# A change to a kernel

A Trainium2 kernel in Tile for eight cores. Each change is traced through the code before it is run; then its result is given, and at the end why.

## The inputs

From the reference program:

~~~python
D_MODEL = 1024
BATCH = 1
SEQ = 2048
DEPTH = 1
N_MIXERS = 4
MIXER_WIDTH = D_MODEL // 4
D_MIX = N_MIXERS * MIXER_WIDTH
SGU_HEADS = 4
SGU_CHUNK = 128
S5_GROUP = 16
S5_GROUPS = MIXER_WIDTH // S5_GROUP
S5_STATE = 64
S5_DT_MIN = 1e-3
S5_DT_MAX = 1e-1
LRU_HEADS = 4
LRU_CONV = 4
LRU_C = 8.0
FOX_HEADS = 4
FOX_HEAD_DIM = MIXER_WIDTH // FOX_HEADS
ATTN_BLOCK = 128
D_FF = 4 * D_MODEL
RMS_EPS = 1e-6
D_IN_PROJ = 8 * MIXER_WIDTH + FOX_HEADS
kernel_name = "hybrid_parallel_heads_sgu_s5_rglru_fox"
_first_inputs = setup_float32
_narrow_inputs = setup_float32
~~~

The reference program's inputs, by name, type and shape, before any split over the cores:

~~~text
x: bfloat16 [1, 2048, 1024]
norm1_g: bfloat16 [1, 1024]
w_in: bfloat16 [1, 1024, 2052]
sgu_norm_g: bfloat16 [1, 256]
sgu_w: bfloat16 [1, 4, 128, 128]
sgu_b: bfloat16 [1, 4, 128]
s5_lambda_re: bfloat16 [1, 16, 64]
s5_lambda_im: bfloat16 [1, 16, 64]
s5_log_dt: bfloat16 [1, 16]
s5_b_re: bfloat16 [1, 16, 64, 16]
s5_b_im: bfloat16 [1, 16, 64, 16]
s5_c_re: bfloat16 [1, 16, 16, 64]
s5_c_im: bfloat16 [1, 16, 16, 64]
s5_d: bfloat16 [1, 256]
s5_glu_w: bfloat16 [1, 256, 256]
s5_glu_b: bfloat16 [1, 256]
lru_conv_w: bfloat16 [1, 4, 256]
lru_conv_b: bfloat16 [1, 256]
lru_wa: bfloat16 [1, 4, 64, 64]
lru_ba: bfloat16 [1, 4, 64]
lru_wx: bfloat16 [1, 4, 64, 64]
lru_bx: bfloat16 [1, 4, 64]
lru_lambda: bfloat16 [1, 256]
fox_fgate_b: bfloat16 [1, 4]
mix_norm_g: bfloat16 [1, 1024]
w_out: bfloat16 [1, 1024, 1024]
norm2_g: bfloat16 [1, 1024]
w_mlp_in: bfloat16 [1, 1024, 4096]
w_mlp_out: bfloat16 [1, 4096, 1024]
final_g: bfloat16 [1024]
~~~

## The kernel

This version passes the check below. Parts that the changes do not touch are left out, as marked.

~~~python
import numpy as np
import ml_dtypes
import concourse.bass as bass
from concourse import mybir
BF = mybir.dt.bfloat16
F32 = mybir.dt.float32
AF = mybir.ActivationFunctionType
ALU = mybir.AluOpType
AX = mybir.AxisListType
EIGHT = ("core_a", "core_b", "hbm")
G8 = [list(range(8))]
EPS = 1e-6
NEG = -1.0e30
TWO_PI = 6.2831850
ONE2 = float(np.uint32(0x3F803F80).view(np.float32))
# ... lines 16 to 27 left out
def _tables():
    bf = ml_dtypes.bfloat16
    ident = np.eye(128, dtype=np.float32).astype(bf)
# ... lines 31 to 43 left out
    grid = np.concatenate([np.arange(17), 16 * np.arange(128)]).astype(np.float32)
    grid = np.broadcast_to(grid, (128, 145)).copy()
    return ident, onehot, masks.astype(bf), grid
def kernel(tc, ins, outs):
    nc = tc.nc
    V, S, T, P, SY = nc.vector, nc.scalar, nc.tensor, nc.gpsimd, nc.sync
# ... lines 50 to 56 left out
    with es:
# ... lines 58 to 60 left out
        sb = mixs.enter_context(tc.sbuf_pool(name="mix", bufs=1))
# ... lines 62 to 66 left out
        def mm(shape, dt=F32, name="mm"):
            return psM.tile(shape, dt, name=name, tag="mm")
        def sm(shape, dt=F32, name="sm"):
            return psS.tile(shape, dt, name=name, tag="sm")
# ... lines 71 to 74 left out
        def po_(shape, dt=F32, name="po"):
            return psO.tile(shape, dt, name=name, tag="po")
# ... lines 77 to 92 left out
        xt = pers.tile([128, 2, 1024], BF, name="xt")
        xin = ins["x"][0].rearrange("(b p) d -> b p d", p=128)
        for b in range(2):
            SY.dma_start(xt[:, b, :], xin[b])
        ident = pers.tile([128, 128], BF, name="ident")
        S.dma_start(ident[:], ident_d[:])
        grow = sb.tile([8, 128], BF, name="grow")
        S.dma_start(grow[:], flat(ins["norm1_g"][:]).rearrange("(r f) -> r f", f=128))
        lre = sb.tile([128, 1], BF, name="lre")
        lim = sb.tile([128, 1], BF, name="lim")
        ldt = sb.tile([128, 1], BF, name="ldt")
        for g in range(2):
            SY.dma_start(ldt[64 * g:64 * g + 64, :], ins["s5_log_dt"][0:1, g:g + 1].broadcast_to([64, 1]))
        SY.dma_start(lim[:], flat(ins["s5_lambda_im"][:]).unsqueeze(1))
        SY.dma_start(lre[:], flat(ins["s5_lambda_re"][:]).unsqueeze(1))
        grid = sb.tile([128, 145], F32, name="grid")
        SY.dma_start(grid[:], grid_d[:])
        w_in = ins["w_in"][0].rearrange("(k p) n -> p k n", p=128)
        win = winp.tile([128, 8, 2052], BF, name="win")
        for k4 in range(2):
            paced(win[:, 4 * k4:4 * k4 + 4, 1536:2052], w_in[:, 4 * k4:4 * k4 + 4, 1536:2052])
        bfb = sb.tile([128, 4], BF, name="bfb")
        SY.dma_start(bfb[:], ins["fox_fgate_b"][0:1, :].broadcast_to([128, 4]))
        lamc = sb.tile([128, 2], BF, name="lamc")
        for t in range(2):
            SY.dma_start(lamc[:, t:t + 1], ins["lru_lambda"][0, 128 * t:128 * t + 128].unsqueeze(1))
        paced(win[:, :, 1280:1536], w_in[:, :, 1280:1536], depth=2)
        braw = sb.tile([128, 2, 16], BF, name="braw")
        craw = sb.tile([32, 2, 2, 64], BF, name="craw")
# ... lines 122 to 124 left out
        for j, n in enumerate(("s5_c_re", "s5_c_im")):
            SY.dma_start(craw[:, j], ins[n][0].rearrange("g h p -> (g h) p").unsqueeze(1).broadcast_to([32, 2, 64]))
        SY.dma_start(drow[:], flat(ins["s5_d"][:]).unsqueeze(1))
        paced(win[:, :, 768:1024], w_in[:, :, 768:1024], depth=2)
        pid = SY.partition_id()
        oneh = pers.tile([128, 24], F32, name="oneh")
        SY.dma_start(oneh[:], onehot_d[bass.ds(pid, 1), :].broadcast_to([128, 24]))
        for lo, hi in ((512, 768), (1024, 1280), (0, 256), (256, 512)):
            paced(win[:, :, lo:hi], w_in[:, :, lo:hi], depth=2)
# ... lines 134 to 140 left out
        CW, CB, BA, BX, LAM, MG, N2, SGB = 0, 8, 10, 12, 14, 16, 24, 32
        masks = sb.tile([128, 512], BF, name="masks")
        SY.dma_start(masks[:], masks_d[bass.ds(pid, 1), :, :].rearrange("o p f -> (o p) f"))
        wg = sb.tile([128, 2, 2, 128], BF, name="wg")
        P.memset(wg[:], 0.0)
        for j, n in enumerate(("lru_wa", "lru_wx")):
            for hh in range(2):
                SY.dma_start(wg[64 * hh:64 * hh + 64, j, :, 64 * hh:64 * hh + 64],
# ... lines 149 to 152 left out
        SY.dma_start(sgg[:], ins["sgu_norm_g"][0:1, :].broadcast_to([128, 256]))
# ... lines 154 to 157 left out
        onec = pers.tile([128, 1], F32, name="onec")
        V.memset(onec[:], 1.0)
# ... lines 160 to 162 left out
        V.memset(onesb[:], 1.0)
        onesf = sb.tile([128, 128], F32, name="onesf")
        V.memset(onesf[:], 1.0)
        triu = sb.tile([128, 128], F32, name="triu")
        P.affine_select(triu[:], onesf[:], [[1, 128]], ALU.is_ge, 0.0, base=0, channel_multiplier=-1)
# ... lines 168 to 184 stand in the diff
        P.memset(gt[:], 0.0)
        P.memset(ca[:], 0.0)
        P.memset(wst[:], 0.0)
        bbb = sb.tile([128, 2, 32], BF, name="bbb")
        P.memset(bbb[:], 0.0)
        junk = pers.tile([128, 1024], BF, name="junk")
        junk2 = sb.tile([128, 256], BF, name="junk2")
        hx = sb.tile([128, 2, 1024], BF, name="hx", tag="hx")
        def rstd(ssn, n, name):
            r = sb.tile([128, n], F32, name=name + "_r")
            V.tensor_scalar(r[:], ssn, EPS, None, ALU.add)
            P.tensor_tensor(r[:], r[:], mhalf[:, 0:n], ALU.pow)
            return r
        def f32copy(src, shape, name):
            t = sb.tile(shape, F32, name=name)
            V.tensor_copy(t[:], src)
            return t
        ss1 = sb.tile([128, 2], F32, name="ss1")
# ... lines 203 to 239 stand in the diff
                for k in range(4):
                    kk = half * 4 + k
                    T.transpose(pt[:, k, :], hx[:, b, kk * 128:kk * 128 + 128], ident[:])
                if b == 0:
                    g = g1[:, half * 4:half * 4 + 4].unsqueeze(2).broadcast_to([128, 4, 128])
                    V.tensor_tensor(hT[:, half * 4:half * 4 + 4, b * 128:b * 128 + 128], pt[:], g, ALU.mult)
                else:
# ... lines 247 to 274 stand in the diff
        def proj(lo):
            pk = mm([128, 256], name="pk")
            for k in range(8):
                T.matmul(pk[:], lhsT=win[:, k, lo:lo + 128], rhs=hT[:, k, :], start=k == 0, stop=k == 7)
            return pk
        def do_k(t):
            pk = proj(1536 + 128 * t)
            for hh in range(2):
# ... lines 283 to 294 stand in the diff
                src = pq[64 * hh:64 * hh + 64, :].rearrange("p (b f) -> p b f", b=2)
                if hh == 0:
# ... lines 297 to 308 stand in the diff
        T.matmul(pcum[:, 0, :], lhsT=triu[:], rhs=fsp[:, 0, :], start=True, stop=True)
        T.matmul(pcum[:, 1, :], lhsT=onesf[:], rhs=fsp[:, 0, :], start=True, stop=False)
        T.matmul(pcum[:, 1, :], lhsT=triu[:], rhs=fsp[:, 1, :], start=False, stop=True)
        fcum = sb.tile([128, 3, 4], F32, name="fcum")
        V.tensor_copy(fcum[:], pcum[:])
        fall = sb.tile([128, 8, 4], F32, name="fall")
# ... lines 315 to 321 stand in the diff
        V.tensor_tensor(fac[:, 2:3], ai[:, 1:2], limf[:], ALU.mult)
        V.scalar_tensor_tensor(fac[:, 0:1], nre[:], lref[:], fac[:, 2:3], ALU.mult, ALU.add)
        V.tensor_tensor(fac[:, 3:4], nre[:], limf[:], ALU.mult)
        V.scalar_tensor_tensor(fac[:, 1:2], ai[:, 1:2], lref[:], fac[:, 3:4], ALU.mult, ALU.subtract)
        V.tensor_scalar(fac[:, 0:2], fac[:, 0:2], den[:], None, ALU.mult)
        bb = sb.tile([128, 2, 16], F32, name="bb")
# ... lines 328 to 330 left out
        V.scalar_tensor_tensor(bb[:, 0, :], braw[:, 0, :], fac[:, 0:1], btmp[:, 0, :], ALU.mult, ALU.subtract)
        V.scalar_tensor_tensor(bb[:, 1, :], braw[:, 1, :], fac[:, 0:1], btmp[:, 1, :], ALU.mult, ALU.add)
        def halves():
            for g in range(2):
                yield slice(64 * g, 64 * g + 64), slice(16 * g, 16 * g + 16)
        def cmul(dst, base, n, negate_im, E, tname):
            t = [sb.tile([128, 17, 16], F32, name="cm%d" % j, tag=tname[j]) for j in range(4)]
            arb = ar[:, 0:n].unsqueeze(2).broadcast_to([128, n, 16])
            aib = ai[:, 0:n].unsqueeze(2).broadcast_to([128, n, 16])
            bre = base[:, 0, :].unsqueeze(1).broadcast_to([128, n, 16])
            bim = base[:, 1, :].unsqueeze(1).broadcast_to([128, n, 16])
            E.tensor_tensor(t[0][:, 0:n, :], arb, bre, ALU.mult)
            E.tensor_tensor(t[1][:, 0:n, :], aib, bim, ALU.mult)
            E.tensor_tensor(t[2][:, 0:n, :], arb, bim, ALU.mult)
            E.tensor_tensor(t[3][:, 0:n, :], aib, bre, ALU.mult)
            for pp, cs in halves():
                E.tensor_tensor(dst[pp, 0, 0:n, cs], t[0][pp, 0:n, :], t[1][pp, 0:n, :], ALU.subtract)
                if negate_im:
                    V.scalar_tensor_tensor(dst[pp, 1, 0:n, cs], t[2][pp, 0:n, :], -1.0, t[3][pp, 0:n, :], ALU.mult, ALU.subtract)
# ... lines 350 to 365 stand in the diff
        V.tensor_reduce(foff[:], fmask[:].rearrange("p r h -> p h r"), AX.X, ALU.add)
        ncc = sb.tile([128, 2, 4], F32, name="ncc")
        V.tensor_tensor(ncc[:], fcum[:, 0:2, :], foff[:].unsqueeze(1).broadcast_to([128, 2, 4]), ALU.add)
        c3 = sb.tile([128, 2, 2, 4, 3], BF, name="c3")
        rem1 = sb.tile([128, 2, 4], F32, name="rem1")
        rem2 = sb.tile([128, 2, 4], F32, name="rem2")
        def dup(t):
            return t[:].unsqueeze(2).broadcast_to([128, 2, 2, 4])
# ... lines 374 to 378 left out
        pc3 = po_([24, 2, 128], BF, name="pc3")
        for b in range(2):
            T.transpose(pc3[:, b, :], c3[:, b].rearrange("p a h j -> p (a h j)"), ident[:])
        src_c = sb.tile([24, 256], BF, name="src_c")
        V.tensor_copy(src_c[:], pc3[:].rearrange("p b f -> p (b f)"))
        with tc.collective(replica_groups=G8, shared_outs=[kaug[:], qaug[:], vaug[:]], sems=1, stream="qkv") as cc:
            inc = 0
            inc += cc.remote_dma_broadcast_einops(kaug[0:64], src_k[:].rearrange("p a h f -> p (a h) f"), remote_sem=cc.sems[0], rearrange="R p S f -> S p R f")
            inc += cc.remote_dma_broadcast_einops(vaug[:, :, :, 0:64], src_v[:].rearrange("p a h b c -> p (a h) b c"), remote_sem=cc.sems[0], rearrange="R p S b c -> S p R b c")
# ... lines 388 to 403 stand in the diff
        src_u = sb.tile([32, 8, 256], BF, name="src_u")
        for t in range(2):
            pu = proj(512 + 128 * t)
            for s_ in range(4):
                if s_ % 2 == 0:
                    V.tensor_copy(src_u[:, 4 * t + s_, :], pu[32 * s_:32 * s_ + 32, :])
                else:
                    S.copy(src_u[:, 4 * t + s_, :], pu[32 * s_:32 * s_ + 32, :])
        with tc.collective(replica_groups=G8, shared_outs=[ust[:]], sems=1, stream="u") as cc:
            inc = 0
            for q in range(4):
                inc += cc.remote_dma_broadcast_einops(ust[32 * q:32 * q + 32, q:q + 2048], src_u[:], remote_sem=cc.sems[0], rearrange="R a S f -> S a (R f)")
            cc.wait_inc(cc.sems[0], inc, acquire=[ust[:]])
        pv = po_([128, NV], BF, name="pv")
# ... lines 418 to 424 stand in the diff
            for m in range(4):
                T.transpose(pw[:, m, :], wst[:, c, 12 - 4 * m:16 - 4 * m, :].rearrange("p a b -> p (a b)"), ident[:])
            S.copy(wT[:, c], pw[:])
        drf = f32copy(drow[:], [32, 1], "drf")
        ddiag = sb.tile([32, 32], BF, name="ddiag")
        V.tensor_scalar(ddiag[:], ident[0:32, 0:32], drf[:], None, ALU.mult)
        pg = sm([32, 16, 32], name="pg")
# ... lines 432 to 437 stand in the diff
        hb = sb.tile([128, 4], F32, name="hb")
        V.tensor_scalar(hb[:], vt[:, BA:BA + 4], 0.5, None, ALU.mult)
        cdiag = sb.tile([128, 4, 2, 128], BF, name="cdiag")
        for k in range(4):
            for t in range(2):
                P.tensor_scalar(cdiag[:, k, t, :], ident[:], vt[:, CW + 2 * k + t:CW + 1 + 2 * k + t], 0.0, ALU.mult, ALU.add)
        kf = kaug[:].rearrange("p r f -> p (r f)")
        src_o = sb.tile([128, 8, 64], BF, name="src_o")
        gate = []
        def s_chunk(i, c0):
# ... lines 448 to 451 left out
            T.matmul(ps[:, 0:cw], lhsT=qaug[0:67, i, :], rhs=kf[0:67, c0:c0 + cw], start=True, stop=not last)
            if last:
                T.matmul(ps[:, cw - 256:cw], lhsT=ident[:], rhs=masks[:, 0:256], start=False, stop=True)
            gate.append(V.tensor_reduce(mx[:, i, c0 // 512:c0 // 512 + 1], ps[:, 0:cw], AX.X, ALU.max, negate=True))
        chunks = [(i, c0) for i in range(8) for c0 in range(0, (2 * i + 2) * 128, 512)]
        s_next = iter(chunks)
        def s_steps(n):
            for _ in range(n):
                s_chunk(*next(s_next))
        def attn_shift(i0, n):
            nm = sb.tile([128, n], F32, name="nm%d" % i0)
            V.tensor_reduce(nm[:], mx[:, i0:i0 + n, :], AX.X, ALU.min)
# ... lines 464 to 467 left out
        def attn_shift2(i0, n, mh):
            pm = sm([2, n, 128], BF, name="pm")
            for j in range(n):
                T.transpose(pm[:, j, :], mh[:, j, :], ident[:])
            V.tensor_copy(qaug[96:98, i0:i0 + n, :], pm[:])
        pTs = {}
        def p_st(i, c0):
# ... lines 475 to 479 left out
            for j in range(c0, c0 + cn):
                last = j >= nk - 2
                o = ps[:, (j - c0) * 128:(j - c0) * 128 + 128]
                T.matmul(o, lhsT=kf[0:98, j * 128:j * 128 + 128], rhs=qaug[0:98, i, :], start=True, stop=not last)
                if last:
                    mc = 256 + 128 * (j - nk + 2)
                    T.matmul(o, lhsT=ident[:], rhs=masks[:, mc:mc + 128], start=False, stop=True)
            S.activation(pTs[i][:, c0:c0 + cn, :], ps[:, 0:cn * 128].rearrange("p (j f) -> p j f", f=128), AF.Exp)
# ... lines 488 to 491 left out
        def attn_p(i0, n, fillers=()):
            po = po_([128, 4, 65], name="po")
# ... lines 494 to 509 left out
            V.reciprocal(rs[:], po[:, 0:n, 64])
            V.tensor_tensor(src_o[:, i0:i0 + n, :], po[:, 0:n, 0:64], rs[:].unsqueeze(2).broadcast_to([128, n, 64]), ALU.mult)
        ynT = pers.tile([128, 8, 256], BF, name="ynT")
        gg = sb.tile([128, 2, 256], BF, name="gg")
        ga = sb.tile([128, 2, 512], BF, name="ga")
        def do_gate(t):
            pc = proj(1024 + 128 * t)
            S.activation(gg[:, t, :], pc[:], AF.Gelu_apprx_tanh)
        def do_a(b):
            pa = mm([128, 512], name="pa")
            for k in range(8):
                T.matmul(pa[:], lhsT=hT[:, k, 128 * b:128 * b + 128], rhs=win[:, k, 0:512], start=k == 0, stop=k == 7)
                if k in (3, 7):
                    s_steps(1)
            S.activation(ga[:, b, :], pa[:], AF.Gelu_apprx_tanh)
        def load_weights():
            w_out = ins["w_out"][0].rearrange("(k p) n -> p k n", p=128)
            for k2 in range(4):
                paced(wo[:, 2 * k2:2 * k2 + 2, :], w_out[:, 2 * k2:2 * k2 + 2, :], depth=2, after=gate[0] if k2 == 0 else None)
            for cg in range(16):
                lo = 256 * (cg % 8)
# ... lines 531 to 549 stand in the diff
            for m in range(4):
                T.matmul(pvs[:, c, :], lhsT=wT[:, c, m, :], rhs=ust[:, 4 * m + 3:4 * m + 3 + 16 * 127 + 1:16], start=m == 0, stop=m == 3)
# ... lines 552 to 559 stand in the diff
        V.tensor_tensor(t5[:], vv[:], sinB, ALU.mult)
        V.tensor_tensor(rt[:, 0, :], rt[:, 0, :], t5[:, 1, :], ALU.add)
        V.tensor_tensor(rt[:, 1, :], rt[:, 1, :], t5[:, 0, :], ALU.subtract)
        rs5 = sb.tile([128, 2, 128], F32, name="rs5", tag="ca2")
        for c in range(2):
            V.tensor_tensor_scan(rs5[:, c, :], rho[:], rt[:, c, :], 0.0, ALU.mult, ALU.add)
        V.tensor_tensor(rt[:], rs5[:], cosB, ALU.mult)
# ... lines 567 to 587 stand in the diff
            l = ust[:, 4 * m + 3:4 * m + 3 + 16 * 127 + 1:16]
            T.matmul(pY[:, 4 * m:16, :], lhsT=l, rhs=gt[:, 0:16 - 4 * m, :], start=m == 0, stop=False)
        for c in range(2):
            T.matmul(pY[:], lhsT=s5s[:, c, 0:128], rhs=ca[:, c, 1:17, :], start=False, stop=c == 1)
        ysrc = sb.tile([128, 512], BF, name="ysrc")
        S.activation(ysrc[:], pY[:].rearrange("p i c -> p (i c)"), AF.Gelu_apprx_tanh)
        yrec = sb.tile([128, 2, 8, 32], BF, name="yrec")
        with tc.collective(replica_groups=G8, shared_outs=[yrec[:]], sems=1, stream="yb") as cc:
            inc = 0
            for b in range(2):
# ... lines 598 to 616 stand in the diff
        S.activation(sq[:], tau[:], AF.Sqrt, scale=0.25)
        for t in range(2):
            S.activation(la[:, t, :], tr_[:, t, :], AF.Exp, bias=sp2[:, 2 + t:3 + t], scale=sp2[:, 2 + t:3 + t])
        trt = sb.tile([128, 2], F32, name="trt")
# ... lines 621 to 634 stand in the diff
                V.tensor_copy(lsum[:, 1, t:t + 1], lh[:, t, 255:256])
        lall = sb.tile([128, 8, 4], F32, name="lall")
        def lru_send():
            with tc.collective(replica_groups=G8, shared_outs=[lall[:]], sems=1, stream="lru") as cc:
                inc = cc.remote_dma_broadcast_einops(lall[:], lsum[:].rearrange("p a b -> p (a b)"), remote_sem=cc.sems[0], repeat="R p f -> S p R f")
# ... lines 640 to 648 left out
        one = lambda: s_steps(1)
        attn_p(0, 4, [one, lru_b, one, lru_scan, one, lru_send])
        s_steps(20 - len(gate))
        mh6 = attn_shift(6, 2)
        psg = sm([128, 4, 128], BF, name="psg")
        for h in range(4):
            T.transpose(psg[:, h, :], sgw[:, h, :], ident[:])
        sgT = sb.tile([128, 4, 128], BF, name="sgT")
        S.copy(sgT[:], psg[:])
# ... lines 658 to 664 stand in the diff
        ya = sb.tile([128, 2, 256], BF, name="ya")
        def sgu_v():
            for b in range(2):
                V.scalar_tensor_tensor(vn[:, :, b, :], ga[:, b, 256:512].rearrange("p (h c) -> p h c", h=4), rv[:, b:b + 1],
                                       sgg[:].rearrange("p (h c) -> p h c", h=4), ALU.mult, ALU.mult)
        def sgu_mix():
            px = mm([128, 4, 2, 64], name="px")
            for h in range(4):
                T.matmul(px[:, h], lhsT=sgT[:, h, :], rhs=vn[:, h, :, :], start=True, stop=True)
            for h in range(4):
                V.scalar_tensor_tensor(ya[:, :, 64 * h:64 * h + 64], px[:, h], vt[:, SGB + h:SGB + 1 + h], ga[:, :, 64 * h:64 * h + 64], ALU.add, ALU.mult)
        gst = {}
# ... lines 677 to 683 stand in the diff
            yb = sb.tile([128, 2, 256], BF, name=name + "_yb", tag="g_yb")
            for b in range(2):
                V.tensor_scalar(yb[:, b, :], y[:, b, :], r[:, b:b + 1], amp, ALU.mult, ALU.mult)
            pt = sm([128, 2, 2, 128], BF, name=name + "_pt")
            for b in range(2):
                for t in range(2):
                    T.transpose(pt[:, t, b, :], yb[:, b, 128 * t:128 * t + 128], ident[:])
            for t in range(2):
                g = vt[:, MG + cblk + t:MG + 1 + cblk + t]
# ... lines 693 to 699 left out
        yc = sb.tile([128, 2, 256], F32, name="yc", tag="L0")
        ycb = sb.tile([128, 2, 256], BF, name="ycb")
        s2 = sb.tile([128, 2, 256], BF, name="s2")
        ssc = sb.tile([128, 2], F32, name="ssc")
        rcb = sb.tile([128, 2, 2], BF, name="rcb")
        def lru_fin():
            for t in range(2):
                V.tensor_tensor_scan(lend[:, t, :], lall[:, :, t], lall[:, :, 2 + t], 0.0, ALU.mult, ALU.add)
            for t in range(2):
# ... lines 709 to 723 stand in the diff
            V.tensor_tensor(rcb[:, 1, :], rc[:], rcb[:, 0, :], ALU.subtract)
            pR = sm([128, 256], name="pR")
            for b in range(2):
                for j in range(2):
                    T.matmul(pR[:, 128 * b:128 * b + 128], lhsT=rcb[:, j, b:b + 1].broadcast_to([128, 128]), rhs=ident[:], start=j == 0, stop=j == 1)
            for t in range(2):
                V.scalar_tensor_tensor(ynT[:, 4 + t, :], ycb[:, t, :], vt[:, MG + 4 + t:MG + 5 + t], pR[:], ALU.mult, ALU.mult)
        yrf = yrec[:].rearrange("p b r c -> p b (r c)")
        ybT = sb.tile([128, 2, 2, 128], BF, name="ybT")
        yg = sb.tile([128, 2, 256], F32, name="yg", tag="tau")
        tg = sb.tile([128, 2, 256], F32, name="tg", tag="ix")
        def glu1():
            pyt = sm([128, 2, 2, 128], BF, name="pyt")
# ... lines 737 to 743 stand in the diff
                for t in range(2):
                    T.matmul(pgl[:, b, :], lhsT=ybT[:, b, t, :], rhs=glw[:, t, :], start=t == 0, stop=False)
                T.matmul(pgl[:, b, :], lhsT=onesb[0:1, :], rhs=glb[:], start=False, stop=True)
            S.activation(tg[:], pgl[:], AF.Tanh, scale=0.5)
        def glu3():
            V.scalar_tensor_tensor(yg[:], tg[:], 1.0, yrf, ALU.add, ALU.mult)
# ... lines 750 to 756 left out
        group_out(yg, 2, "gb_", amp=0.5, perm=True)
        x2f = pers.tile([128, 2, 1024], F32, name="x2f")
        x2b = sb.tile([128, 2, 1024], BF, name="x2b", tag="hx")
        h2T = pers.tile([128, 8, 256], BF, name="h2T")
        pws = {}
        for b in range(2):
            for n in range(2):
                pw = (st if b == 0 else pt_)([128, 512], name="pwo")
                cs = slice(512 * n, 512 * n + 512)
                T.matmul(pw[:], lhsT=ident[:], rhs=xt[:, b, cs], start=True, stop=False)
                for k in (0, 1, 4, 5, 2, 3):
                    T.matmul(pw[:], lhsT=ynT[:, k, 128 * b:128 * b + 128], rhs=wo[:, k, cs], start=False, stop=False)
                pws[b, n] = pw
        ssd = sb.tile([128, 2], F32, name="ssd")
        S.activation(junk[:, 0:256], yd[:, 0, :], AF.Square, scale=1.0 / 16, accum_out=ssd[:, 0:1])
        V.scalar_tensor_tensor(junk2[:], yd[:, 1, :], 1.0 / 256, yd[:, 1, :], ALU.mult, ALU.mult, accum_out=ssd[:, 1:2])
        rd = rstd(ssd[:], 2, "rd")
        pdt = sm([128, 2, 2, 128], BF, name="pdt")
# ... lines 775 to 777 left out
        for b in range(2):
            for t in range(2):
                T.transpose(pdt[:, b, t, :], ydn[:, b, 128 * t:128 * t + 128], ident[:])
            for t in range(2):
                g = vt[:, MG + 6 + t:MG + 7 + t]
# ... lines 783 to 786 left out
        for b in range(2):
            for n in range(2):
                pw = pws[b, n]
                cs = slice(512 * n, 512 * n + 512)
                for k in range(6, 8):
                    T.matmul(pw[:], lhsT=ynT[:, k, 128 * b:128 * b + 128], rhs=wo[:, k, cs], start=False, stop=k == 7)
                if n == 0:
                    V.tensor_copy(x2b[:, b, cs], pw[:])
                else:
                    S.copy(x2b[:, b, cs], pw[:])
        for b in range(2):
            for n in range(2):
                pt = (mm if n == 0 else po_)([128, 4, 128], BF, name="pt2")
                for k in range(4):
                    kk = n * 4 + k
                    T.transpose(pt[:, k, :], x2b[:, b, kk * 128:kk * 128 + 128], ident[:])
                if n == 0:
                    g = vt[:, N2 + n * 4:N2 + n * 4 + 4].unsqueeze(2).broadcast_to([128, 4, 128])
                    V.tensor_tensor(h2T[:, n * 4:n * 4 + 4, b * 128:b * 128 + 128], pt[:], g, ALU.mult)
                else:
                    for k in range(4):
                        kk = n * 4 + k
                        S.mul(h2T[:, kk, b * 128:b * 128 + 128], pt[:, k, :], vt[:, N2 + kk:N2 + kk + 1])
# ... lines 810 to 819 left out
        sb = late
        ss2 = sb.tile([128, 2], F32, name="ss2")
        for b in range(2):
            S.activation(junk[:], x2f[:, b, :], AF.Square, scale=1.0 / 32, accum_out=ss2[:, b:b + 1])
        rsq = sb.tile([128, 2], F32, name="rsq")
        V.tensor_scalar(rsq[:], ss2[:], EPS, None, ALU.add)
        V.reciprocal(rsq[:], rsq[:])
# ... lines 827 to 829 left out
        for m in range(32):
            ph = mm([128, 256], name="ph")
# ... lines 832 to 840 left out
        for b in range(2):
# ... lines 842 to 844 left out
            for n in range(2):
                cs = slice(512 * n, 512 * n + 512)
                pm0 = st([128, 512], name="pm0")
                for m in range(32):
                    T.matmul(pm0[:], lhsT=hid[:, m, 128 * b:128 * b + 128], rhs=w2t[m][:, cs], start=m == 0, stop=m == 31)
                V.scalar_tensor_tensor(x3[:, cs], pm0[:], rsq[:, b:b + 1], x2f[:, b, cs], ALU.mult, ALU.add)
                S.activation(junk[:, 0:512], x3[:, cs], AF.Square, scale=1.0 / 32, accum_out=ss3[:, n:n + 1])
                if n == 0:
                    V.tensor_scalar(ss3[:, 0:1], ss3[:, 0:1], EPS, None, ALU.add)
                    V.tensor_tensor(x3[:, cs], x3[:, cs], fgb[:, cs], ALU.mult)
            r3 = sb.tile([128, 1], F32, name="r3%d" % b)
            V.tensor_tensor(r3[:], ss3[:, 0:1], ss3[:, 1:2], ALU.add)
            P.tensor_tensor(r3[:], r3[:], mhalf[:, 0:1], ALU.pow)
# ... lines 858 to 864 left out
~~~

## The check

Each version is built for the chip and then run in the instruction-level simulator with its race detector on. The run must end, and the outputs must be finite and agree with the reference within bounds. A version can fail by a data race, a semaphore race, a deadlock, NaN or inf, wrong values, a read of memory that it has not written, or a refusal by the build. The simulator fills memory that was never written with NaN and refuses most reads of bytes that still belong to an earlier tile. Tile gives a tile its slot at its first write; tiles of one tag take their slots in the order in which the code first writes them, while other ready work may be reordered; a deadlock over slots is found when the kernel is built. The race detector takes semaphore waits and drains, with what follows from them, as order. Queue order serves between TensorE's matmuls and transposes, except in the row-tile case below; on another engine it does not order a compute instruction's write after an earlier compute instruction's read, whatever the distance. It also counts as data races, when nothing orders them, two engines on one PSUM bank and 32-partition quadrant, reads included; two matmuls from different row tiles of one tiling mode into one bank and quadrant; and two Pool instructions in which different Q7 cores both read or both write the same 16 partitions, the cores being counted from each operand's start partition. A wait on an engine's compute instruction covers its earlier compute instructions. Most reads of SBUF or PSUM bytes last written under another tensor's name are refused, padding included.

## Change 1, to the kernel above

~~~diff
--- before.py
+++ after.py
@@ -168,17 +168,10 @@
         kaug = sb.tile([98, 8, 256], BF, name="kaug")
         qaug = sb.tile([98, 8, 128], BF, name="qaug")
         vaug = sb.tile([128, 8, 2, 80], BF, name="vaug")
-        V.memset(kaug[64:96, :, :].rearrange("p r f -> p (r f)").bitcast(F32), 0.0)
-        V.memset(kaug[96:98, :, :].rearrange("p r f -> p (r f)").bitcast(F32), ONE2)
-        V.memset(qaug[64:96, :, :].rearrange("p r f -> p (r f)").bitcast(F32), 0.0)
-        V.memset(qaug[64:67, :, :].rearrange("p r f -> p (r f)").bitcast(F32), ONE2)
+        ust = sb.tile([128, 2052], BF, name="ust")
+        mx = sb.tile([128, 8, 4], F32, name="mx")
+        s5s = sb.tile([128, 2, 130], BF, name="s5s")
         P.memset(vaug[:, :, :, 64:65], 1.0)
-        ust = sb.tile([128, 2052], BF, name="ust")
-        V.memset(ust[:, 0:4], 0.0)
-        mx = sb.tile([128, 8, 4], F32, name="mx")
-        V.memset(mx[:], 3.0e38)
-        s5s = sb.tile([128, 2, 130], BF, name="s5s")
-        V.memset(s5s[:, :, 0:1], 0.0)
         gt = sb.tile([128, 16, 32], BF, name="gt")
         ca = sb.tile([128, 2, 17, 32], BF, name="ca")
         wst = sb.tile([128, 2, 16, 32], BF, name="wst")
@@ -203,37 +196,28 @@
         V.scalar_tensor_tensor(hx[:, 1, :], xt[:, 0, :], 1.0 / 1024, xt[:, 0, :], ALU.mult, ALU.mult, accum_out=ss1[:, 0:1])
         S.activation(junk[:], xt[:, 1, :], AF.Square, scale=1.0 / 32, accum_out=ss1[:, 1:2])
         r1 = [rstd(ss1[:, b:b + 1], 1, "n1%d" % b) for b in range(2)]
+        limf = f32copy(lim[:], [128, 1], "limf")
+        dtt = sb.tile([128, 1], F32, name="dtt")
+        S.activation(dtt[:], ldt[:], AF.Exp)
         pg1 = sm([128, 8], BF, name="pg1")
         T.transpose(pg1[:], grow[:], ident[0:8, 0:8])
         g1 = sb.tile([128, 8], F32, name="g1")
         V.tensor_copy(g1[:], pg1[:])
-        lref = f32copy(lre[:], [128, 1], "lref")
-        limf = f32copy(lim[:], [128, 1], "limf")
-        dtt = sb.tile([128, 1], F32, name="dtt")
-        S.activation(dtt[:], ldt[:], AF.Exp)
-        den = sb.tile([128, 1], F32, name="den")
-        V.tensor_tensor(den[:], lref[:], lref[:], ALU.mult)
-        V.scalar_tensor_tensor(den[:], limf[:], limf[:], den[:], ALU.mult, ALU.add)
-        V.reciprocal(den[:], den[:])
         thp = sb.tile([128, 1], F32, name="thp")
         V.tensor_scalar(thp[:], limf[:], dtt[:], 1.0 / (2.0 * np.pi), ALU.mult, ALU.mult)
-        xdt = sb.tile([128, 1], F32, name="xdt")
-        V.tensor_tensor(xdt[:], lref[:], dtt[:], ALU.mult)
-        magt = sb.tile([128, 17], F32, name="magt")
-        S.activation(magt[:], grid[:, 0:17], AF.Exp, scale=xdt[:])
         tph = sb.tile([128, 2, 145], F32, name="tph")
         V.tensor_scalar(tph[:, 0, :], grid[:], thp[:], None, ALU.mult)
         V.tensor_scalar(tph[:, 1, :], grid[:], thp[:], 0.25, ALU.mult, ALU.add)
+        V.tensor_scalar(hx[:, 0, :], xt[:, 0, :], r1[0][:], None, ALU.mult)
         rnd = sb.tile([128, 2, 145], F32, name="rnd")
         MAGIC = 12582912.0
         V.tensor_scalar(rnd[:], tph[:], MAGIC, None, ALU.add)
         V.tensor_scalar(rnd[:], rnd[:], MAGIC, None, ALU.subtract)
+        V.tensor_scalar(hx[:, 1, :], xt[:, 1, :], r1[1][:], None, ALU.mult)
         V.tensor_tensor(tph[:], tph[:], rnd[:], ALU.subtract)
         sc = sb.tile([128, 2, 145], F32, name="sc")
         S.activation(sc[:], tph[:], AF.Sin, scale=TWO_PI)
         hT = sb.tile([128, 8, 256], BF, name="hT")
-        for b in range(2):
-            V.tensor_scalar(hx[:, b, :], xt[:, b, :], r1[b][:], None, ALU.mult)
         for b in range(2):
             for half in range(2):
                 pt = (st if half == 0 else pt_)([128, 4, 128], BF, name="pt")
@@ -247,28 +231,31 @@
                     for k in range(4):
                         kk = half * 4 + k
                         S.mul(hT[:, kk, 128:256], pt[:, k, :], g1[:, kk:kk + 1])
-        fyl = sb.tile([128, 10], F32, name="fyl")
-        V.tensor_copy(fyl[:, 8:10], lamc[:])
-        pf = po_([128, 2, 4], name="pf")
-        for b in range(2):
-            for k in range(8):
-                T.matmul(pf[:, b, :], lhsT=hT[:, k, 128 * b:128 * b + 128], rhs=win[:, k, 2048:2052], start=k == 0, stop=k == 7)
-        fy = fyl[:, 0:8].rearrange("p (b h) -> p b h", b=2)
-        V.tensor_tensor(fy, pf[:], bfb[:].unsqueeze(1).broadcast_to([128, 2, 4]), ALU.add)
-        fa = sb.tile([128, 10], F32, name="fa")
-        V.scalar_tensor_tensor(fa[:], fyl[:], -1.0, fyl[:], ALU.mult, ALU.max)
-        fe = sb.tile([128, 10], F32, name="fe")
-        S.activation(fe[:], fa[:], AF.Exp, scale=-1.0)
-        fl = sb.tile([128, 10], F32, name="fl")
-        S.activation(fl[:], fe[:], AF.Ln, bias=onec[:])
-        fm = sb.tile([128, 10], F32, name="fm")
-        V.tensor_scalar(fm[:], fyl[:], -1.0, 0.0, ALU.mult, ALU.max)
+        lref = f32copy(lre[:], [128, 1], "lref")
+        xdt = sb.tile([128, 1], F32, name="xdt")
+        V.tensor_tensor(xdt[:], lref[:], dtt[:], ALU.mult)
+        magt = sb.tile([128, 17], F32, name="magt")
+        S.activation(magt[:], grid[:, 0:17], AF.Exp, scale=xdt[:])
+        den = sb.tile([128, 1], F32, name="den")
+        V.tensor_tensor(den[:], lref[:], lref[:], ALU.mult)
+        V.scalar_tensor_tensor(den[:], limf[:], limf[:], den[:], ALU.mult, ALU.add)
+        V.reciprocal(den[:], den[:])
         ar = sb.tile([128, 17], F32, name="ar")
         ai = sb.tile([128, 17], F32, name="ai")
         V.tensor_tensor(ar[:], magt[:], sc[:, 1, 0:17], ALU.mult)
         V.tensor_tensor(ai[:], magt[:], sc[:, 0, 0:17], ALU.mult)
         sinT = sc[:, 0, 17:145]
         cosT = sc[:, 1, 17:145]
+        fyl = sb.tile([128, 10], F32, name="fyl")
+        V.tensor_copy(fyl[:, 8:10], lamc[:])
+        fy = fyl[:, 0:8].rearrange("p (b h) -> p b h", b=2)
+        V.memset(kaug[64:96, :, :].rearrange("p r f -> p (r f)").bitcast(F32), 0.0)
+        V.memset(kaug[96:98, :, :].rearrange("p r f -> p (r f)").bitcast(F32), ONE2)
+        V.memset(qaug[64:96, :, :].rearrange("p r f -> p (r f)").bitcast(F32), 0.0)
+        V.memset(qaug[64:67, :, :].rearrange("p r f -> p (r f)").bitcast(F32), ONE2)
+        V.memset(ust[:, 0:4], 0.0)
+        V.memset(mx[:], 3.0e38)
+        V.memset(s5s[:, :, 0:1], 0.0)
         src_k = sb.tile([64, 2, 4, 256], BF, name="src_k")
         src_q = sb.tile([64, 2, 4, 128], BF, name="src_q")
         src_v = sb.tile([128, 2, 4, 2, 64], BF, name="src_v")
@@ -283,12 +270,13 @@
                 V.tensor_copy(src_k[:, 0, 2 * t + hh, :], pk[64 * hh:64 * hh + 64, :])
                 S.copy(src_k[:, 1, 2 * t + hh, :], pk[64 * hh:64 * hh + 64, :])
         def do_v(b):
-            pvv = mm([128, 256], name="pvv")
+            pvv = mm([128, 260], name="pvv")
             for k in range(8):
-                T.matmul(pvv[:], lhsT=hT[:, k, 128 * b:128 * b + 128], rhs=win[:, k, 1792:2048], start=k == 0, stop=k == 7)
-            pv4 = pvv[:].rearrange("p (h c) -> p h c", h=4)
+                T.matmul(pvv[:], lhsT=hT[:, k, 128 * b:128 * b + 128], rhs=win[:, k, 1792:2052], start=k == 0, stop=k == 7)
+            V.tensor_tensor(fy[:, b, :], pvv[:, 256:260], bfb[:], ALU.add)
+            pv4 = pvv[:, 0:256].rearrange("p (h c) -> p h c", h=4)
             V.tensor_copy(src_v[:, 0, :, b, :], pv4)
-            S.copy(src_v[:, 1, :, b, :], pv4)
+            return pv4
         def do_q(t):
             pq = proj(1280 + 128 * t)
             for hh in range(2):
@@ -297,12 +285,25 @@
                     V.tensor_scalar(src_q[:, :, 2 * t + hh, :], src, 0.125, None, ALU.mult)
                 else:
                     S.mul(src_q[:, :, 2 * t + hh, :], src, 0.125)
+        pvA = do_v(0)
+        pvB = do_v(1)
+        fa = sb.tile([128, 10], F32, name="fa")
+        V.scalar_tensor_tensor(fa[:], fyl[:], -1.0, fyl[:], ALU.mult, ALU.max)
+        fm = sb.tile([128, 10], F32, name="fm")
+        V.tensor_scalar(fm[:], fyl[:], -1.0, 0.0, ALU.mult, ALU.max)
+        fe = sb.tile([128, 10], F32, name="fe")
+        S.activation(fe[:], fa[:], AF.Exp, scale=-1.0)
+        fl = sb.tile([128, 10], F32, name="fl")
+        S.activation(fl[:], fe[:], AF.Ln, bias=onec[:])
+        for b, pv4 in ((0, pvA), (1, pvB)):
+            V.tensor_copy(src_v[:, 1, :, b, :], pv4)
         do_k(0)
-        do_k(1)
         fspl = sb.tile([128, 10], F32, name="fspl")
         V.tensor_tensor(fspl[:], fm[:], fl[:], ALU.add)
         fsp = fspl[:, 0:8].rearrange("p (b h) -> p b h", b=2)
-        do_v(0)
+        pct = sm([128, 2, 32], BF, name="pct")
+        for j in range(2):
+            T.transpose(pct[:, j, :], craw[:, j, :, :].rearrange("p a b -> p (a b)"), ident[0:32, 0:32])
         pcum = po_([128, 3, 4], name="pcum")
         T.matmul(pcum[:, 2, :], lhsT=onesf[:], rhs=fsp[:, 0, :], start=True, stop=False)
         T.matmul(pcum[:, 2, :], lhsT=onesf[:], rhs=fsp[:, 1, :], start=False, stop=True)
@@ -315,7 +316,7 @@
         with tc.collective(replica_groups=G8, shared_outs=[fall[:]], sems=1, stream="f") as cc:
             inc = cc.remote_dma_broadcast_einops(fall[:], fcum[:, 2, :], remote_sem=cc.sems[0], repeat="R p f -> S p R f")
             cc.wait_inc(cc.sems[0], inc, acquire=[fall[:]])
-        do_v(1)
+        do_k(1)
         nre = sb.tile([128, 1], F32, name="nre")
         V.tensor_scalar(nre[:], ar[:, 1:2], -1.0, None, ALU.add)
         fac = sb.tile([128, 4], F32, name="fac")
@@ -350,16 +351,21 @@
                 else:
                     E.tensor_tensor(dst[pp, 1, 0:n, cs], t[2][pp, 0:n, :], t[3][pp, 0:n, :], ALU.add)
         cmul(wst, bb, 16, False, P, ("tau", "ix", "la", "ti"))
-        for pp, cs in halves():
-            V.tensor_copy(bbb[pp, :, cs], bb[pp])
-        do_q(0)
-        pct = sm([128, 2, 32], BF, name="pct")
-        for j in range(2):
-            T.transpose(pct[:, j, :], craw[:, j, :, :].rearrange("p a b -> p (a b)"), ident[0:32, 0:32])
-        do_q(1)
         cz = sb.tile([128, 2, 16], F32, name="cz")
         for pp, cs in halves():
             V.tensor_copy(cz[pp], pct[pp, :, cs])
+        do_q(0)
+        cmul(ca, cz, 17, True, V, ("ca0", "ca1", "ca2", "ca3"))
+        do_q(1)
+        for pp, cs in halves():
+            V.tensor_copy(bbb[pp, :, cs], bb[pp])
+        cx = sb.tile([128, 2, 260], BF, name="cx")
+        hsrc = sb.tile([128, 2, 4], BF, name="hsrc")
+        for t in range(2):
+            pc = proj(768 + 128 * t)
+            S.copy(cx[:, t, 4:260], pc[:])
+            S.copy(hsrc[:, t, :], pc[:, 252:256])
+        hall = sb.tile([128, 8, 2, 4], BF, name="hall")
         fmask = sb.tile([128, 8, 4], F32, name="fmask")
         foff = sb.tile([128, 4], F32, name="foff")
         V.tensor_tensor(fmask[:], fall[:], oneh[:, 8:16].unsqueeze(2).broadcast_to([128, 8, 4]), ALU.mult)
@@ -388,16 +394,6 @@
             inc += cc.remote_dma_broadcast_einops(qaug[0:64], src_q[:].rearrange("p a h f -> p (a h) f"), remote_sem=cc.sems[0], rearrange="R p S f -> S p R f")
             inc += cc.remote_dma_broadcast_einops(kaug[64:67], src_c[:], remote_sem=cc.sems[0], rearrange="R (S j) f -> S j R f", sizes={"j": 3})
             cc.wait_inc(cc.sems[0], inc, acquire=[kaug[:], qaug[:], vaug[:]])
-        cx = sb.tile([128, 2, 260], BF, name="cx")
-        for t in range(2):
-            pc = proj(768 + 128 * t)
-            if t == 0:
-                V.tensor_copy(cx[:, t, 4:260], pc[:])
-            else:
-                S.copy(cx[:, t, 4:260], pc[:])
-        hsrc = sb.tile([128, 2, 4], BF, name="hsrc")
-        V.tensor_copy(hsrc[:], cx[:, :, 256:260])
-        hall = sb.tile([128, 8, 2, 4], BF, name="hall")
         with tc.collective(replica_groups=G8, shared_outs=[hall[:]], sems=1, stream="halo") as cc:
             inc = cc.remote_dma_broadcast_einops(hall[:], hsrc[:], remote_sem=cc.sems[0], repeat="R p t f -> S p R t f")
             cc.wait_inc(cc.sems[0], inc, acquire=[hall[:]])
@@ -418,7 +414,6 @@
         T.transpose(pv[:], vrow[:], ident[0:NV, 0:NV])
         vt = pers.tile([128, NV], F32, name="vt")
         V.tensor_copy(vt[:], pv[:])
-        cmul(ca, cz, 17, True, V, ("ca0", "ca1", "ca2", "ca3"))
         wT = sb.tile([128, 2, 4, 128], BF, name="wT")
         for c in range(2):
             pw = (sm if c == 0 else po_)([128, 4, 128], BF, name="pw")
@@ -432,6 +427,10 @@
         T.matmul(pg[:], lhsT=bbb[:, 0, :], rhs=ca[:, 0, 0:16, :], start=True, stop=False)
         T.matmul(pg[:], lhsT=bbb[:, 1, :], rhs=ca[:, 1, 0:16, :], start=False, stop=False)
         T.matmul(pg[:, 0, :], lhsT=ident[0:32, 0:32], rhs=ddiag[:], start=False, stop=True)
+        for q in range(4):
+            (V.tensor_copy if q % 2 == 0 else S.copy)(gt[32 * q:32 * q + 32, 3 - q:16, :], pg[:, 0:13 + q, :])
+        rho = sb.tile([128, 128], F32, name="rho")
+        V.tensor_copy(rho[:], magt[:, 16:17].broadcast_to([128, 128]))
         sp2 = sb.tile([128, 4], F32, name="sp2")
         V.tensor_scalar(sp2[:, 0:2], fspl[:, 8:10], 2.0, None, ALU.mult)
         V.tensor_scalar(sp2[:, 2:4], fspl[:, 8:10], -4.0, None, ALU.mult)
@@ -531,19 +530,39 @@
                 for k4 in range(2):
                     paced(wm1[cg // 8][:, 4 * k4:4 * k4 + 4, lo:lo + 256], w1[:, 4 * k4:4 * k4 + 4, 256 * cg:256 * cg + 256], depth=2)
             SY.dma_start(fgb[:], ins["final_g"][:].unsqueeze(0).broadcast_to([128, 1024]))
+        do_gate(0)
+        do_gate(1)
         s_steps(2)
-        do_gate(0)
+        hm = sb.tile([128, 8, 8], F32, name="hm")
+        ohp = oneh[:, 0:8].unsqueeze(2).broadcast_to([128, 8, 8])
+        V.tensor_tensor(hm[:], hall[:].rearrange("p r t f -> p r (t f)"), ohp, ALU.mult)
+        hsel = sb.tile([128, 8], F32, name="hsel")
+        V.tensor_reduce(hsel[:], hm[:].rearrange("p r f -> p f r"), AX.X, ALU.add)
+        V.tensor_copy(cx[:, :, 0:4], hsel[:].rearrange("p (t f) -> p t f", t=2))
+        xc = sb.tile([128, 2, 256], BF, name="xc")
+        for t in range(2):
+            pc = mm([128, 256], name="pcv")
+            for k in range(4):
+                T.matmul(pc[:], lhsT=cdiag[:, k, t, :], rhs=cx[:, t, 1 + k:257 + k], start=k == 0, stop=k == 3)
+            S.activation(xc[:, t, :], pc[:], AF.Identity, bias=vt[:, CB + t:CB + 1 + t])
+        tr_ = sb.tile([128, 2, 256], F32, name="tr_", tag="L0")
+        trs = sb.tile([128, 2], F32, name="trs")
+        ti_ = sb.tile([128, 2, 256], F32, name="ti_", tag="ti")
+        tau = sb.tile([128, 2, 256], F32, name="tau", tag="tau")
+        la = sb.tile([128, 2, 256], F32, name="la", tag="la")
+        lsum = sb.tile([128, 2, 2], F32, name="lsum")
+        for t in range(2):
+            pg2 = mm([128, 2, 256], name="pg2")
+            for j in range(2):
+                T.matmul(pg2[:, j, :], lhsT=wg[:, j, t, :], rhs=xc[:, t, :], start=True, stop=True)
+            S.activation(tr_[:, t, :], pg2[:, 0, :], AF.Tanh, bias=hb[:, t:t + 1], scale=0.5, accum_out=trs[:, t:t + 1])
+            S.activation(ti_[:, t, :], pg2[:, 1, :], AF.Tanh, bias=hb[:, 2 + t:3 + t], scale=0.5)
+            S.activation(tau[:, t, :], tr_[:, t, :], AF.Tanh, bias=sp2[:, t:t + 1], scale=sp2[:, t:t + 1])
         s_steps(2)
-        do_gate(1)
-        V.tensor_copy(gt[0:32, 3:16, :], pg[:, 0:13, :])
-        S.copy(gt[32:64, 2:16, :], pg[:, 0:14, :])
-        s_steps(2)
+        do_a(0)
         mh0 = attn_shift(0, 4)
-        V.tensor_copy(gt[64:96, 1:16, :], pg[:, 0:15, :])
-        S.copy(gt[96:128, 0:16, :], pg[:, 0:16, :])
-        do_a(0)
+        do_a(1)
         attn_shift2(0, 4, mh0)
-        do_a(1)
         vv = sb.tile([128, 2, 128], F32, name="vv", tag="ca3")
         pvs = mm([128, 2, 128], name="pvs")
         for c in range(2):
@@ -552,8 +571,6 @@
         S.copy(vv[:], pvs[:])
         rt = sb.tile([128, 2, 128], F32, name="rt", tag="ca0")
         t5 = sb.tile([128, 2, 128], F32, name="t5", tag="ca1")
-        rho = sb.tile([128, 128], F32, name="rho")
-        V.tensor_copy(rho[:], magt[:, 16:17].broadcast_to([128, 128]))
         cosB = cosT.unsqueeze(1).broadcast_to([128, 2, 128])
         sinB = sinT.unsqueeze(1).broadcast_to([128, 2, 128])
         V.tensor_tensor(rt[:], vv[:], cosB, ALU.mult)
@@ -567,21 +584,6 @@
         V.tensor_tensor(t5[:], rs5[:], sinB, ALU.mult)
         V.tensor_tensor(s5s[:, 0, 1:129], rt[:, 0, :], t5[:, 1, :], ALU.subtract)
         V.tensor_tensor(s5s[:, 1, 1:129], rt[:, 1, :], t5[:, 0, :], ALU.add)
-        hm = sb.tile([128, 8, 8], F32, name="hm")
-        ohp = oneh[:, 0:8].unsqueeze(2).broadcast_to([128, 8, 8])
-        V.tensor_tensor(hm[:], hall[:].rearrange("p r t f -> p r (t f)"), ohp, ALU.mult)
-        hsel = sb.tile([128, 8], F32, name="hsel")
-        V.tensor_reduce(hsel[:], hm[:].rearrange("p r f -> p f r"), AX.X, ALU.add)
-        V.tensor_copy(cx[:, :, 0:4], hsel[:].rearrange("p (t f) -> p t f", t=2))
-        xc = sb.tile([128, 2, 256], BF, name="xc")
-        for t in range(2):
-            pc = mm([128, 256], name="pcv")
-            for k in range(4):
-                T.matmul(pc[:], lhsT=cdiag[:, k, t, :], rhs=cx[:, t, 1 + k:257 + k], start=k == 0, stop=k == 3)
-            if t == 0:
-                V.tensor_scalar(xc[:, t, :], pc[:], vt[:, CB + t:CB + 1 + t], None, ALU.add)
-            else:
-                S.activation(xc[:, t, :], pc[:], AF.Identity, bias=vt[:, CB + t:CB + 1 + t])
         s_steps(1)
         pY = sm([128, 16, 32], name="pY")
         for m in range(4):
@@ -598,19 +600,6 @@
                 inc += cc.remote_dma_broadcast_einops(yrec[:, b], ysrc[b::2, :], remote_sem=cc.sems[0],
                                                       rearrange="R (S a) (i c) -> S (a i) R c", sizes={"a": 8, "i": 16})
             cc.wait_inc(cc.sems[0], inc, acquire=[yrec[:]])
-        tr_ = sb.tile([128, 2, 256], F32, name="tr_", tag="L0")
-        trs = sb.tile([128, 2], F32, name="trs")
-        ti_ = sb.tile([128, 2, 256], F32, name="ti_", tag="ti")
-        tau = sb.tile([128, 2, 256], F32, name="tau", tag="tau")
-        la = sb.tile([128, 2, 256], F32, name="la", tag="la")
-        lsum = sb.tile([128, 2, 2], F32, name="lsum")
-        for t in range(2):
-            pg2 = mm([128, 2, 256], name="pg2")
-            for j in range(2):
-                T.matmul(pg2[:, j, :], lhsT=wg[:, j, t, :], rhs=xc[:, t, :], start=True, stop=True)
-            S.activation(tr_[:, t, :], pg2[:, 0, :], AF.Tanh, bias=hb[:, t:t + 1], scale=0.5, accum_out=trs[:, t:t + 1])
-            S.activation(ti_[:, t, :], pg2[:, 1, :], AF.Tanh, bias=hb[:, 2 + t:3 + t], scale=0.5)
-            S.activation(tau[:, t, :], tr_[:, t, :], AF.Tanh, bias=sp2[:, t:t + 1], scale=sp2[:, t:t + 1])
         s_steps(1)
         mh4 = attn_shift(4, 2)
         sq = sb.tile([128, 2, 256], F32, name="sq", tag="sq")
@@ -621,14 +610,15 @@
         V.scalar_tensor_tensor(trt[:], trs[:], 256.0, sp2[:, 2:4], ALU.add, ALU.mult)
         S.activation(lsum[:, 0, :], trt[:], AF.Exp)
         ix = sb.tile([128, 2, 256], F32, name="ix", tag="ix")
-        V.scalar_tensor_tensor(ix[:], ti_[:], 1.0, xc[:], ALU.add, ALU.mult)
+        P.tensor_scalar(ti_[:], ti_[:], 1.0, 1.0, ALU.add, ALU.mult)
+        P.tensor_tensor(ix[:], ti_[:], xc[:], ALU.mult)
         attn_shift2(4, 2, mh4)
         s_steps(1)
         lh = sb.tile([128, 2, 256], F32, name="lh", tag="tau")
         lb = ti_
         def lru_b():
-            V.scalar_tensor_tensor(ix[:], la[:], 1.0, ix[:], ALU.add, ALU.mult)
-            V.tensor_tensor(lb[:], sq[:], ix[:], ALU.mult)
+            P.tensor_tensor(ix[:], sq[:], ix[:], ALU.mult)
+            V.scalar_tensor_tensor(lb[:], la[:], 1.0, ix[:], ALU.add, ALU.mult)
         def lru_scan():
             for t in range(2):
                 V.tensor_tensor_scan(lh[:, t, :], la[:, t, :], lb[:, t, :], 0.0, ALU.mult, ALU.add)
@@ -658,7 +648,7 @@
         P.affine_select(sgT[:], sgT[:], [[0, 4], [1, 128]], ALU.is_ge, 0.0, base=0, channel_multiplier=-1)
         ssv = sb.tile([128, 2], F32, name="ssv")
         for b in range(2):
-            V.scalar_tensor_tensor(junk2[:], ga[:, b, 256:512], 1.0 / 256, ga[:, b, 256:512], ALU.mult, ALU.mult, accum_out=ssv[:, b:b + 1])
+            S.activation(junk[:, 0:256], ga[:, b, 256:512], AF.Square, scale=1.0 / 16, accum_out=ssv[:, b:b + 1])
         rv = rstd(ssv[:], 2, "nv")
         attn_shift2(6, 2, mh6)
         vn = sb.tile([128, 4, 2, 64], BF, name="vn")
@@ -677,7 +667,7 @@
         def group_ss(y, name, amp=1.0):
             ss = sb.tile([128, 2], F32, name=name + "_ss")
             for b in range(2):
-                V.scalar_tensor_tensor(junk2[:], y[:, b, :], amp * amp / 256, y[:, b, :], ALU.mult, ALU.mult, accum_out=ss[:, b:b + 1])
+                S.activation(junk[:, 0:256], y[:, b, :], AF.Square, scale=amp / 16, accum_out=ss[:, b:b + 1])
             gst[name] = rstd(ss[:], 2, name)
         def group_out(y, cblk, name, amp=1.0, perm=False):
             r = gst[name]
@@ -709,15 +699,14 @@
                 V.scalar_tensor_tensor(lpk[:, t, :], lend[:, t, :], 1.0, oneh[:, 0:8], ALU.mult, ALU.mult, accum_out=hin[:, t:t + 1])
             for t in range(2):
                 V.tensor_tensor_scan(yc[:, t, :], la[:, t, :], lb[:, t, :], hin[:, t:t + 1], ALU.mult, ALU.add)
-            V.tensor_tensor(ycb[:], yc[:], gg[:], ALU.mult)
-            V.tensor_tensor(s2[:], ycb[:], ycb[:], ALU.mult)
+            P.tensor_tensor(ycb[:], yc[:], gg[:], ALU.mult)
+            S.activation(s2[:], ycb[:], AF.Square, scale=1.0 / 16)
         def lru_norm():
             pss = sm([128, 2], name="pss")
             for b in range(2):
                 for t in range(2):
                     T.matmul(pss[:, b:b + 1], lhsT=s2[:, t, 128 * b:128 * b + 128], rhs=onesb[:, 0:1], start=t == 0, stop=t == 1)
-            V.tensor_scalar(ssc[:], pss[:], 1.0 / 256, None, ALU.mult)
-            gst["rc"] = rstd(ssc[:], 2, "rc")
+            gst["rc"] = rstd(pss[:], 2, "rc")
         def lru_norm2():
             rc = gst["rc"]
             V.tensor_copy(rcb[:, 0, :], rc[:])
@@ -737,7 +726,7 @@
             for b in range(2):
                 for t in range(2):
                     T.transpose(pyt[:, b, t, :], yrf[:, b, 128 * t:128 * t + 128], ident[:])
-            V.tensor_copy(ybT[:], pyt[:])
+            S.copy(ybT[:], pyt[:])
         def glu2():
             pgl = mm([128, 2, 256], name="pgl")
             for b in range(2):
~~~

### Trace

1. Diff in order.
   - Persistent tiles: the memsets of `kaug`, `qaug`, `ust`, `mx`, `s5s` move below the transposes into `hT`.
   - S5 set-up: `lref`, `xdt`, `magt`, `den` move later, and the two `hx` scalings are interleaved.
   - `pf` (po tag) is gone; `pvv` in mm grows to [128,260] and yields `fy`.
   - Both `do_v` come first; their second copies move to V after `fa`, `fm`, `fe`, `fl`.
   - `pct` (sm) is transposed earlier, and `do_k(1)` moves below collective "f".
   - `cmul(ca...)`, `cx`, `hsrc`, `hall` move up. `gt` copies and `rho` move up to just after `pg`.
   - Main part: the gates, conv and `pg2` block move ahead of `do_a(0)`, and one `s_steps(2)` disappears.
   - `ix` and `lru_b` are re-associated, partly on Pool. Squares move to ScalarE; `ssc` loses its write; `ybT` is copied by S.

2. Memsets moved. Is any byte read before its fill? After its fill, `mx` is first written by `s_chunk`, far below. `kaug`, `qaug` and `ust` are filled before the "qkv" and "u" collectives that name them in `shared_outs`. `s5s[:, :, 0:1]` is filled before the `pY` matmul. All fills keep their names.

3. `hx`. The first accumulation writes `hx[:, 1, :]` as scratch, and `V.tensor_scalar(hx[:, 1, :], xt[:, 1, :], r1[1][:]...)` still overwrites it later. The transposes then read scaled data in both halves.

4. `pvv`. 260 fp32 is 1040 bytes, inside a 2 KiB bank, and N=260 is below 512. The columns 1792:2052 are loaded by the `1536:2052` transfer. Each `V.tensor_tensor(fy[:, b, :], pvv[:, 256:260], bfb[:], ...)` has one PSUM input, which VectorE allows. `fa` reads all ten columns: 0:4, 4:8 from the two calls, 8:10 from `lamc`. Two `pvv` are alive together; the pool's buffer count is left out. With two slots, `do_k(0)` gets one after the `src_v[:, 1, :, 0, :]` copy, which needs nothing from `do_k`.

5. `pct` in sm: the order is `pg1`, `pct`, then `pw`, `pg`, as before. Its readers `cz` come before the next sm tile. `cmul(ca, ...)` needs `cz`, `ar`, `ai` and the Pool memset of `ca`, all earlier. The tags ca0 to ca3 are followed by `rt`, `t5`, `rs5`, `vv` in the old order.

6. `hsrc`. Before, it was `cx[:, :, 256:260]`, which is `pc` column 252 to 255 rounded to bf16. Now `S.copy(hsrc[:, t, :], pc[:, 252:256])` takes the same four columns. `V.tensor_copy(cx[:, :, 0:4], ...)` still precedes the convolution.

7. `gt` loop: q=0 writes 3:16 from 0:13 (13 rows), q=1 2:16 from 0:14, q=2 1:16 from 0:15, q=3 0:16 from 0:16. The shapes match the deleted lines. V and S take turns on one bank and quadrant; Tile's tracking serializes same-bank pairs of engines.

8. Elementwise rewrites. `ix=(ti+1)*xc`, then `sq*ix`, then `(la+1)*ix`: the same product. The Pool operands are all SBUF. Squares: scale `amp / 16` gives amp²/256. `s2` with scale 1/16 makes `pss` the mean, so `rstd(pss[:], 2, "rc")` may drop the 1/256; its V add reads PSUM and its Pool `pow` works on SBUF `r`. `S.copy(ybT[:], pyt[:])` is a legal PSUM read. `ssc` is now neither written nor read.

9. Score chunks. `chunks` has ceil((2i+2)·128/512) entries per i: 1, 1, 2, 2, 3, 3, 4, 4, in all 20. So `attn_shift(0, 4)` needs 6 done and `attn_shift(4, 2)` needs 12. Old count: 2+2+2 = 6 at `mh0`; two `do_a` add 4 (each steps at k 3 and 7) = 10; two single steps = 12 at `mh4`. It fitted exactly.

10. New count: 2, 4, then `do_a(0)` makes 6 at `mh0 = attn_shift(0, 4)`, which is right. `do_a(1)` makes 8, the single step before `pY` 9, the one after "yb" 10, and `mh4 = attn_shift(4, 2)` follows. Chunks 7, 8, 9 are i=4; chunk 10 is (5, 0). Chunks 11 and 12, (5, 512) and (5, 1024), are not yet traced. Does a later line make it up? `s_steps(20 - len(gate))` completes the 20, but after `mh4` has been formed and `attn_shift2(4, 2, mh4)` has written `qaug[96:98]`. Dependencies follow trace order, so the late writes come after the read.

11. What does `mh4` hold for i=5? `mx[:, 5, 1:3]` is still 3.0e38 from the memset, so nothing is unwritten. `V.tensor_reduce(nm[:], ..., ALU.min)` returns minus the maximum over keys 0 to 511 only, while row i=5 covers 1536 keys. Does that change the result? Softmax ignores a shift, so a short shift is harmless unless `AF.Exp` overflows.

12. The scores contain the cumulative forget term: `kaug[64:67]` takes the three bf16 pieces of `ncc`, against `qaug` rows of ones. `ncc` is a running sum of softplus(-y), growing with key position; no query term is printed that would bound it. The latest key of block 5 lies roughly 770 to 1000 positions past key 511. At a logit near 0 each step adds about 0.69, so the excess is hundreds, while fp32 exp overflows near 88. Overflow needs a mean step above about 0.1. A strongly positive `fox_fgate_b` (about 3 and up) would avoid it; its values are not printed. The split into three pieces suggests large sums.

13. On overflow `pTs[5]` has inf, the row sum `po[:, 0:n, 64]` is inf, the reciprocal is 0, and inf·0 is NaN in `src_o`.

14. Weighing: the tile orders, PSUM use and re-associations close. The stale maximum of block 5 is certain on every schedule; its effect depends on the forget bias. The forecast is inf from the Exp of block 5, spreading as NaN, with a pass left possible if decay is slow.

Verdict before the run: it produces NaN or inf (chance of passing: 30 in 100).

### Result

The version produced NaN or inf.

~~~text
concourse.bass_interp.WorkerFailure: Worker process crashed during simulation: 2 (exit code 1), 4 (exit code 1), 6 (exit code 1), 8 (exit code 1)
Worker 2 raised bass_rust.NonfiniteError: dt.float32@pst_1015_set:[[512, 128], [1, 512]]_acted has 31092 nonfinite elements, 47.442626953125%
(The other workers' errors are in this exception's `raised`, and on stderr.)
~~~

## Trying a fix

Step 10 found it: `mh4` is formed after 10 chunks instead of 12. Worker 2's 31092 nonfinite elements in `pst_1015`, 47.4 percent of an activated [128, 512] tile, are likely the `AF.Exp` overflow of steps 12 and 13. Two chunks must precede `attn_shift(4, 2)`.

~~~diff
--- before.py
+++ after.py
@@ -601,5 +601,5 @@
                                                       rearrange="R (S a) (i c) -> S (a i) R c", sizes={"a": 8, "i": 16})
             cc.wait_inc(cc.sems[0], inc, acquire=[yrec[:]])
-        s_steps(1)
+        s_steps(3)
         mh4 = attn_shift(4, 2)
         sq = sb.tile([128, 2, 256], F32, name="sq", tag="sq")
~~~

The count becomes 2, 4, 6, 8, 9 and then 12 at `mh4`, so all three maxima of i=5 are traced before the reduction. `mh0` keeps its 6, and the single steps that follow reach 16 as in the passing kernel, leaving 4 for `s_steps(20 - len(gate))`. Three chunks in a row only take score tiles that their reductions free. What may remain is a second fault, hidden so far, in the Pool products or the moved squares; it seems less likely than a pass. Chance of passing: 85 in 100.

The patched version passed the check.

The run confirms that two more score chunks before `mh4` end the nonfinite values; the patched version was not run on a chip. The patch cures the fault and undoes no line of the change. It gives up only that these two chunks could be traced later. By the count, `s_steps(3)` before `pY` would serve as well. That three chunks in a row take score tiles freed by their reductions is a guess at left-out lines of `s_chunk`. That the single steps reach 16 takes it that the left-out lines of `attn_p` call each filler once and that the other left-out lines add no step; the patch needs only the 12 before `mh4`.

## Why change 1 failed

A softmax shift must keep every exponential that is taken inside the range of fp32. This kernel gets such a shift from the maximum over every key of the row, and the 3.0e38 in `mx` is neutral under `ALU.min`, so an untraced chunk drops out of the shift unseen. Before the change, the deleted `s_steps(2)` brought the count to exactly what `attn_shift(4, 2)` needs.

A chip would be harmed too (not run): the code's shift is short there as well, so Exp gets inputs beyond its fp32 range. Whether it then gives inf or a saturated value is not settled here; either makes the rows of block 5 in `src_o` wrong.

The trace in hindsight. The forecast was right. Steps 9 to 11 decided it, and their numbers recount correctly. One detail of step 1 is off: the gates already stood ahead of `do_a(0)`, and only the convolution and the `pg2` block move there; no count changes by it. Step 12 rested on the unprinted `fox_fgate_b`; the nonfinite result, gone once the count was restored, settles that the excess is large enough for these inputs. Step 13's later NaN in `src_o` was never reached, since the run stopped at the nonfinite activation result. Step 4's slots rested on a left-out buffer count; the patched version, with the same tiles, builds and runs.

To carry over. When interleaved work steps are moved or dropped, recount how many have been traced before each consumer: a neutral initial value in an accumulated maximum lets a short count read initialised but incomplete data.
